# A change to a kernel

A Trainium2 kernel in Tile for eight cores. Each change is traced through the code before it is run; then its result is given, and at the end why.

## The inputs

From the reference program:

~~~python
D_MODEL = 1024
BATCH = 1
SEQ = 1024
DEPTH = 1
CHUNK = 64
Q_BLOCK = 128
PLE_DIM = 256
GLA_HEADS = 4
GLA_DK = D_MODEL // 8
GLA_DV = D_MODEL // 4
GLA_LOWRANK = 16
GLA_TAU = 16.0
SB_HEADS = 8
SB_DH = D_MODEL // 8
GLA_QK = GLA_HEADS * GLA_DK
GLA_V = GLA_HEADS * GLA_DV
SB_W = SB_HEADS * SB_DH
EPS = 1e-6
kernel_name = "hybrid_gla_stickbreak_gated_block"
_drawn_inputs = setup_float32
def setup_float32(seed: int = 0) -> dict:
    key = jax.random.key(0)
    ks = jax.random.split(key, 16)
    d_in = _d_in()
    f32 = jnp.float32
    def nrm(k, shape, fan_in):
        return jax.random.normal(k, shape, f32) * (fan_in ** -0.5)
    def gain(k, shape):
        return 1.0 + 0.05 * jax.random.normal(k, shape, f32)
    return {
        "x": jax.random.normal(ks[0], (BATCH, SEQ, D_MODEL), f32),
        "p": jax.random.normal(ks[1], (DEPTH, BATCH, SEQ, PLE_DIM), f32),
        "g_mix": gain(ks[2], (DEPTH, D_MODEL)),
        "w_in": nrm(ks[3], (DEPTH, D_MODEL, d_in), D_MODEL),
        "w_alpha": nrm(ks[4], (DEPTH, GLA_LOWRANK, GLA_QK), GLA_LOWRANK),
        "b_alpha": 0.5 + 0.1 * jax.random.normal(ks[5], (DEPTH, GLA_QK), f32),
        "g_gla_out": gain(ks[6], (DEPTH, GLA_HEADS, GLA_DV)),
        "w_out_gla": nrm(ks[7], (DEPTH, GLA_V, D_MODEL), GLA_V),
        "w_out_sb": nrm(ks[8], (DEPTH, SB_W, D_MODEL), SB_W),
        "w_out": nrm(ks[9], (DEPTH, D_MODEL, D_MODEL), D_MODEL),
        "g_ple": gain(ks[10], (DEPTH, D_MODEL)),
        "w_ple_gate": nrm(ks[11], (DEPTH, D_MODEL, D_MODEL), D_MODEL),
        "w_ple": nrm(ks[12], (DEPTH, PLE_DIM, D_MODEL), PLE_DIM),
        "g_final": gain(ks[13], (D_MODEL,)),
    }
def setup_float32(seed=0):
    import zlib
    import numpy as np
    out = dict(_drawn_inputs(seed))
    spreads = {}
    factors = {'b_alpha': 4.586, 'g_gla_out': 3.976, 'g_ple': 20.903}
    for name, (base, spread) in spreads.items():
        noise = np.random.default_rng([zlib.crc32(name.encode()), seed]).standard_normal(out[name].shape)
        drawn = base * np.exp(spread * noise) if base else spread * noise
        out[name] = __import__('jax').numpy.asarray(drawn.astype(out[name].dtype))
    for name, factor in factors.items():
        out[name] = (out[name] * factor).astype(out[name].dtype)
    return out
def setup_inputs():
    return {k: jnp.asarray(v).astype(jnp.bfloat16) for k, v in setup_float32(0).items()}
~~~

## The kernel

This version passes the check below. Parts that the changes do not touch are left out, as marked.

~~~python
import numpy as np
import concourse.bass as bass
import concourse.tile as tile
from concourse import libnrt, mybir
from concourse.masks import make_identity
from concourse.kernels.custom_comms.mesh import (
    tile_mesh_allgather_device,
    tile_mesh_alltoall_device,
)
BF = mybir.dt.bfloat16
F16 = mybir.dt.float16
F32 = mybir.dt.float32
ACTF = mybir.ActivationFunctionType
ALU = mybir.AluOpType
GROUPS = [list(range(8))]
EPS = 1e-6
CLAMP = 40.0
OFF_QA, OFF_KA, OFF_VA, OFF_LR, OFF_GA = 0, 512, 1024, 2048, 2064
OFF_QB, OFF_KB, OFF_VB, OFF_GB, OFF_M = 3088, 4112, 5136, 6160, 7184
def input_shard_spec():
    pair = ("core_a", "core_b")
    return {
        "w_alpha": (None, None, pair),
        "b_alpha": (None, pair),
        "g_gla_out": (None, pair, None),
    }
def kernel(tc, ins, outs):
# ... lines 28 to 37 left out
    with ExitStack() as st:
        cp = st.enter_context(tc.sbuf_pool(name="const", bufs=1))
        wp = st.enter_context(tc.sbuf_pool(name="wts", bufs=1))
        big = st.enter_context(tc.sbuf_pool(name="big", bufs=1))
        KB = 1024
        RX, RM, RH, RW, RT = 0, 16 * KB, 48 * KB, 64 * KB, 86 * KB
        RB = 94 * KB
        sp = st.enter_context(tc.sbuf_pool(name="sp", bufs=1))
        sb = st.enter_context(tc.sbuf_pool(name="sb", bufs=3))
        pacc = st.enter_context(tc.psum_pool(name="pacc", bufs=3))
        pz = st.enter_context(tc.psum_pool(name="pz", bufs=4))
        po = st.enter_context(tc.psum_pool(name="po", bufs=1))
        xt = []
        def xload(i):
            t = big.tile([128, 1024], BF, name=f"xt{i}", offset=RX + i * 2 * KB)
            nc.sync.dma_start(out=t[:], in_=x_d[i * 128:(i + 1) * 128, :])
            xt.append(t)
        wnext = [RW]
        def wload(off, n, name):
            t = big.tile([128, 8, n], BF, name=name, offset=wnext[0])
            wnext[0] += 16 * n
            nc.sync.dma_start(out=t[:], in_=w_in[:, :, bass.ds(off, n)])
            return t
        prow = cp.tile([19, 128], BF, name="prow")
        xload(0)
        xload(1)
        nc.gpsimd.dma_start(out=prow[0:8, :], in_=ins["g_mix"][0].rearrange("(k p) -> k p", p=128))
        nc.gpsimd.dma_start(out=prow[8:16, :], in_=ins["g_ple"][0].rearrange("(k p) -> k p", p=128))
        nc.gpsimd.dma_start(out=prow[16:17, :], in_=ins["b_alpha"][:, :])
        nc.gpsimd.dma_start(out=prow[17:19, :], in_=ins["g_gla_out"][0, 0].rearrange("(b p) -> b p", p=128))
# ... lines 68 to 78 left out
        wlr = wp.tile([128, 8, 16], BF, name="wlr")
        nc.sync.dma_start(out=wlr[:], in_=w_in[:, :, OFF_LR:OFF_LR + 16])
        wal = wp.tile([16, 128], BF, name="wal")
        nc.sync.dma_start(out=wal[:], in_=ins["w_alpha"][0])
        wka = wload(OFF_KA + head * 128, 128, "wka")
        wva = wload(OFF_VA + head * 256, 256, "wva")
        wqa = wload(OFF_QA + head * 128, 128, "wqa")
        x_own = sp.tile([128, 1024], BF, name="x_own")
        p_own = sp.tile([128, 256], BF, name="p_own")
        for a in range(2):
            nc.sync.dma_start(out=x_own[a * 64:(a + 1) * 64, :], in_=x_d[bass.ds(pid * 64 + a * 512, 64), :])
            nc.sync.dma_start(out=p_own[a * 64:(a + 1) * 64, :], in_=p_d[bass.ds(pid * 64 + a * 512, 64), :])
        flag_t = nc.inline_tensor(np.tile(np.array([[0.0], [1.0]], np.float32), (4, 128)).reshape(8, 128), name="flagtab")
        flag = cp.tile([128, 1], F32, name="flag")
        nc.sync.dma_start(out=flag[:], in_=flag_t[bass.ds(pid, 1), :].rearrange("o p -> p o"))
        wm = big.tile([128, 8, 2048], BF, name="wm", offset=RM)
        nc.sync.dma_start(out=wm[:], in_=w_in[:, :, OFF_M:OFF_M + 2048])
        def wfull(key, name, k=8, off=None):
            t = wp.tile([128, k, 1024], BF, name=name) if off is None else big.tile([128, k, 1024], BF, name=name, offset=off)
            nc.sync.dma_start(out=t[:], in_=ins[key][0].rearrange("(k p) c -> p k c", p=128))
            return t
        wpl = wfull("w_ple", "wpl", 2)
        wos = wfull("w_out_sb", "wos")
        gfin = cp.tile([128, 1024], BF, name="gfin")
        nc.sync.dma_start(out=gfin[:], in_=ins["g_final"][:].unsqueeze(0).to_broadcast([128, 1024]))
        ident = cp.tile([128, 128], BF, name="ident")
        make_identity(nc, ident[:])
        mhalf = cp.tile([128, 1], F32, name="mhalf")
        nc.gpsimd.memset(mhalf[:], -0.5)
        identf = cp.tile([128, 128], F32, name="identf")
        nc.gpsimd.tensor_copy(out=identf[:], in_=ident[:])
        onesm = cp.tile([128, 128], F32, name="onesm")
        nc.gpsimd.memset(onesm[:], 1.0)
        nc.scalar.preload_act_table_set("sigmoid_and_others")
        ptp = pz.tile([128, 8, 128], BF, name="pt", tag="z")
        nc.tensor.transpose(ptp[:, 0, 0:20][:, 0:19], prow[:], ident[0:19, 0:19])
        pcol = cp.tile([128, 19], F32, name="pcol")
        nc.vector.tensor_copy(out=pcol[:], in_=ptp[:, 0, 0:19])
        gm, gple, bal, gg = pcol[:, 0:8], pcol[:, 8:16], pcol[:, 16:17], pcol[:, 17:19]
        NOSYNC = mybir.DependencyInfo(mybir.DependencyClass.NoSync, mybir.DependencyReason.DATA)
        def after(inst, *prev):
            for q in prev:
                tc.add_manual_dep(inst.ins, q.ins.name, NOSYNC, reason="activation table order")
            return inst
        sig_insts, exp_insts, pre = [], [], []
        def act_el(**kw):
            i = after(nc.scalar.activation(**kw), pre[0])
            exp_insts.append(i)
            return i
        def rms_rs(src, name, n=1024):
            junk = sb.tile([128, 1024], BF, name="junk", bufs=1)
            ss = sb.tile([128, 1], F32, name="ss", bufs=4)
            nc.scalar.activation(out=junk[:], in_=src, func=ACTF.Square, accum_out=ss[:])
            rs = sb.tile([128, 1], F32, name="rs", bufs=4)
            nc.gpsimd.tensor_scalar(out=rs[:], in0=ss[:], scalar1=1.0 / n, scalar2=EPS, op0=ALU.mult, op1=ALU.add)
            nc.gpsimd.tensor_tensor(out=rs[:], in0=rs[:], in1=mhalf[:], op=ALU.pow)
            return rs
        def transpose_to(dst, src, gain):
            pt = pz.tile([128, 8, 128], BF, name="pt", tag="z")
            for k in range(8):
                nc.tensor.transpose(pt[:, k, :], src[:, k * 128:(k + 1) * 128], ident[:])
            if gain is None:
                nc.vector.tensor_copy(out=dst, in_=pt[:])
            else:
                nc.vector.tensor_tensor(out=dst, in0=pt[:], in1=gain.unsqueeze(2).to_broadcast([128, 8, 128]), op=ALU.mult)
        hT = big.tile([128, 8, 1024], BF, name="hT", offset=RH)
        hTo = sp.tile([128, 8, 128], BF, name="hTo")
        def norm_tile(src, dst):
            rs = rms_rs(src[:], "x")
            xn = big.tile([128, 1024], BF, name="xn", offset=RW + 4 * KB)
            nc.vector.tensor_scalar(out=xn[:], in0=src[:], scalar1=rs[:], scalar2=None, op0=ALU.mult)
            transpose_to(dst, xn, gm)
        ssx = cp.tile([128, 8], F32, name="ssx")
        rsn = cp.tile([128, 8], F32, name="rsn")
        rsB = sp.tile([128, 1024], F32, name="rsB")
        def raw_tile(i):
            transpose_to(hT[:, :, i * 128:(i + 1) * 128], xt[i], gm)
            junk = sb.tile([128, 1024], BF, name="junk", bufs=1)
            nc.scalar.activation(out=junk[:], in_=xt[i][:], func=ACTF.Square, accum_out=ssx[:, i:i + 1])
        def rs_half(hf):
            sl = slice(hf * 4, hf * 4 + 4)
            nc.gpsimd.tensor_scalar(out=rsn[:, sl], in0=ssx[:, sl], scalar1=1.0 / 1024, scalar2=EPS, op0=ALU.mult, op1=ALU.add)
            nc.gpsimd.tensor_tensor(out=rsn[:, sl], in0=rsn[:, sl], in1=mhalf[:].to_broadcast([128, 4]), op=ALU.pow)
            dg = sb.tile([128, 4, 128], F32, name="dg", tag="zc", bufs=4)
            nc.gpsimd.tensor_tensor(out=dg[:], in0=identf[:].unsqueeze(1).to_broadcast([128, 4, 128]),
                                    in1=rsn[:, sl].unsqueeze(2).to_broadcast([128, 4, 128]), op=ALU.mult)
            ps = pacc.tile([128, 512], F32, name="acc")
            nc.tensor.matmul(ps[:], lhsT=onesm[:], rhs=dg[:].rearrange("p a b -> p (a b)"), start=True, stop=True)
            nc.vector.tensor_copy(out=rsB[:, hf * 512:(hf + 1) * 512], in_=ps[:])
        def projT(w, col, m, src, lo, n=512):
            ps = pacc.tile([128, 512], F32, name="acc")
            for k in range(8):
                nc.tensor.matmul(ps[:m, :n], lhsT=w[:, k, col:col + m], rhs=src[:, k, lo:lo + n],
                                 start=(k == 0), stop=(k == 7))
            return ps
        xoff = [RX]
        def xtmp(name):
            t = big.tile([128, 512], F32, name=name, offset=xoff[0])
            xoff[0] += 2 * KB
            return t
        def silu_from(ps, rsb, gain, name):
            g = xtmp(name + "_g")
            nc.vector.tensor_tensor(out=g[:], in0=ps, in1=rsb, op=ALU.mult)
            e = xtmp(name + "_e")
            sig_insts.append(nc.scalar.activation(out=e[:], in_=g[:], func=ACTF.Sigmoid))
            r = sp.tile([128, 512], BF, name=name)
            if gain is None:
                nc.gpsimd.tensor_tensor(out=r[:], in0=g[:], in1=e[:], op=ALU.mult)
            else:
                nc.vector.scalar_tensor_tensor(out=r[:], in0=g[:], scalar=gain, in1=e[:], op0=ALU.mult, op1=ALU.mult)
            return r
        scale = 128.0 ** -0.5
        sgb, sga = [], []
        qTb = sp.tile([128, 1024], BF, name="qTb")
        kTb = sp.tile([128, 1024], BF, name="kTb")
        def sb_gate(hf):
            sl = slice(hf * 512, (hf + 1) * 512)
            ps = projT(wgb, 0, 128, hT, hf * 512)
            sgb.append(silu_from(ps[:], rsB[:, sl], None, f"sgb{hf}"))
        def sb_k(hf):
            sl = slice(hf * 512, (hf + 1) * 512)
            ps = projT(wkb, 0, 128, hT, hf * 512)
            nc.vector.tensor_tensor(out=kTb[:, sl], in0=ps[:], in1=rsB[:, sl], op=ALU.mult)
        def sb_q(hf):
            sl = slice(hf * 512, (hf + 1) * 512)
            ps = projT(wqb, 0, 128, hT, hf * 512)
            nc.vector.scalar_tensor_tensor(out=qTb[:, sl], in0=ps[:], scalar=scale, in1=rsB[:, sl], op0=ALU.mult, op1=ALU.mult)
        for i in range(4):
            raw_tile(i)
# ... lines 208 to 215 left out
        ntri = cp.tile([128, 128], F16, name="ntri")
# ... lines 217 to 219 left out
        nones = cp.tile([128, 128], F16, name="nones")
        nc.gpsimd.memset(nones[:], -1.0)
        ones = cp.tile([128, 128], BF, name="ones")
        nc.gpsimd.memset(ones[:], 1.0)
        m01 = cp.tile([128, 128], F16, name="m01")
# ... lines 225 to 227 left out
        mneg = cp.tile([128, 128], BF, name="mneg")
# ... lines 229 to 231 left out
        mpast = cp.tile([128, 4, 128], mybir.dt.int8, name="mpast")
        mfut = cp.tile([128, 4, 128], mybir.dt.int8, name="mfut")
        tm = sb.tile([128, 4, 128], BF, name="tm", tag="q2", bufs=2)
# ... lines 235 to 239 left out
        tm2 = sb.tile([128, 4, 128], BF, name="tm2", tag="q2", bufs=2)
# ... lines 241 to 245 left out
        rmask = cp.tile([128, 8, 64], F32, name="rmask")
        nc.gpsimd.memset(rmask[:], 1.0)
        nc.gpsimd.memset(rmask[:, :, 0:1], 0.0)
        epsb = cp.tile([128, 1], F32, name="epsb")
        nc.gpsimd.memset(epsb[:], EPS)
        oneb = cp.tile([128, 1], F32, name="oneb")
        nc.gpsimd.memset(oneb[:], 1.0)
        hTh = big.tile([128, 8, 512], BF, name="hTh", offset=RT)
        nc.vector.tensor_copy(out=hTh[:], in_=hT[:, :, bass.ds((vpid % 2) * 512, 512)])
        rsBh = sp.tile([128, 512], F32, name="rsBh")
        nc.vector.tensor_copy(out=rsBh[:], in_=rsB[:, bass.ds((vpid % 2) * 512, 512)])
        rsnh = cp.tile([128, 4], F32, name="rsnh")
        nc.vector.tensor_copy(out=rsnh[:], in_=rsn[:, bass.ds((vpid % 2) * 4, 4)])
        for b in range(2):
            ps = projT(wga, b * 128, 128, hTh, 0)
            sga.append(silu_from(ps[:], rsBh[:], gg[:, b:b + 1], f"sga{b}"))
        pre.append(after(nc.scalar.preload_act_table_set("natural_log_exp_and_others"), *sig_insts))
        sb_k(1)
        sb_q(1)
        vb = sp.tile([128, 8, 128], BF, name="vb")
        for b2 in range(2):
            ps = pacc.tile([128, 512], F32, name="acc")
            for bb in range(4):
                b = b2 * 4 + bb
                for k in range(8):
                    nc.tensor.matmul(ps[:, bb * 128:(bb + 1) * 128], lhsT=hT[:, k, b * 128:(b + 1) * 128],
                                     rhs=wvb[:, k, :], start=(k == 0 and bb == 0), stop=(k == 7), skip_group_check=True)
            nc.vector.tensor_tensor(out=vb[:, b2 * 4:b2 * 4 + 4, :], in0=ps[:].rearrange("p (a b) -> p a b", b=128),
                                    in1=rsn[:, b2 * 4:b2 * 4 + 4].unsqueeze(2).to_broadcast([128, 4, 128]), op=ALU.mult)
        sendB = sp.tile([128, 8, 128], BF, name="sendB")
        sendA = sp.tile([128, 8, 128], BF, name="sendA")
        for g in range(2):
            oT = po.tile([128, 512], F32, name="oT")
            lacc = sb.tile([128, 512], F16, name="lacc", tag="lacc", bufs=2)
            nc.gpsimd.memset(lacc[:], 0.0)
            jmax = 4 * g + 3
            for j in range(jmax, -1, -1):
# ... lines 283 to 286 left out
                z = pz.tile([128, 512], F32, name="z", tag="z")
                kj = kTb[:, j * 128:(j + 1) * 128]
                nc.tensor.matmul(z[:, :n], lhsT=kj, rhs=qTb[:, t0:t0 + n], start=True, stop=True, skip_group_check=True)
                zc = sb.tile([128, 512], F32, name="zc", tag="zc", bufs=4)
# ... lines 291 to 293 left out
                L = sb.tile([128, 512], F16, name="L", tag="L", bufs=3)
# ... lines 295 to 301 left out
                w = sb.tile([128, 512], BF, name="w", tag="w", bufs=2)
                act_el(out=w[:, :n], in_=z[:, :n], func=ACTF.Exp)
                if j > 0:
                    nc.gpsimd.tensor_tensor(out=lacc[:, o0:o0 + n], in0=lacc[:, o0:o0 + n], in1=L[:, :n], op=ALU.add)
                nc.tensor.matmul(oT[:, o0:o0 + n], lhsT=vb[:, j, :], rhs=w[:, :n], start=(j == jmax), stop=(j == 0),
                                 skip_group_check=True)
            s = sgb[g]
            nc.vector.tensor_tensor(out=sendB[:, :, g * 64:64 + g * 64], in0=oT[:].rearrange("p (s t) -> p s t", t=64),
                                    in1=s[:].rearrange("p (s t) -> p s t", t=64), op=ALU.mult)
        recvB = big.tile([128, 8, 128], BF, name="recvB", offset=RB)
        tile_mesh_alltoall_device(tc, recvB[:], sendB[:], replica_groups=GROUPS)
        def softplus_neg(u, bias):
            xoff[0] = RX
            ny = xtmp("ny")
            nc.vector.tensor_scalar(out=ny[:], in0=u, scalar1=-1.0, scalar2=bias, op0=ALU.mult, op1=ALU.add)
            zc = xtmp("nzc")
            nc.vector.tensor_scalar(out=zc[:], in0=ny[:], scalar1=CLAMP, scalar2=None, op0=ALU.min)
            act_el(out=zc[:], in_=zc[:], func=ACTF.Exp)
            act_el(out=zc[:], in_=zc[:], func=ACTF.Ln, bias=oneb[:])
            spt = xtmp("spt")
            nc.vector.tensor_tensor(out=spt[:], in0=zc[:], in1=ny[:], op=ALU.max)
            return spt
        nbal = cp.tile([128, 1], F32, name="nbal")
        nc.gpsimd.tensor_scalar(out=nbal[:], in0=bal, scalar1=-1.0, scalar2=None, op0=ALU.mult)
        ps = projT(wlr, 0, 16, hTh, 0)
        lrT = sp.tile([16, 512], BF, name="lrT")
        nc.vector.tensor_tensor(out=lrT[:], in0=ps[:16, :], in1=rsBh[:16, :], op=ALU.mult)
        ups = pacc.tile([128, 512], F32, name="acc")
        nc.tensor.matmul(ups[:], lhsT=wal[:], rhs=lrT[:], start=True, stop=True)
        spt = softplus_neg(ups[:], nbal[:])
        cs = big.tile([128, 8, 64], F32, name="cs", offset=RX + 8 * KB)
# ... lines 333 to 335 left out
        eb = sp.tile([128, 8, 64], F32, name="eb")
        enb = sp.tile([128, 8, 64], F32, name="enb")
# ... lines 338 to 341 left out
        ctot = cp.tile([128, 8], F32, name="ctot")
        nc.vector.tensor_copy(out=ctot[:], in_=cs[:, :, 63])
        cinc = cp.tile([128, 9], F32, name="cinc")
        nc.vector.memset(cinc[:, 0:1], 0.0)
        onesf = cp.tile([128, 8], F32, name="onesf")
# ... lines 347 to 349 left out
        dpre = cp.tile([128, 8], F32, name="dpre")
        act_el(out=dpre[:], in_=cinc[:, 0:8], func=ACTF.Exp, scale=-1.0 / 16)
        ebr = big.tile([128, 512], F32, name="ebr", offset=RX + 10 * KB)
        enbr = big.tile([128, 512], F32, name="enbr", offset=RX + 12 * KB)
# ... lines 354 to 356 left out
        kd = sp.tile([128, 512], BF, name="kd")
        ki = sp.tile([128, 512], BF, name="ki")
        nc.vector.tensor_tensor(out=kd[:], in0=kps[:], in1=enbr[:], op=ALU.mult)
        nc.vector.tensor_tensor(out=ki[:], in0=kps[:], in1=ebr[:], op=ALU.mult)
        ke = sp.tile([128, 8, 64], BF, name="ke")
# ... lines 362 to 364 left out
        keT = sp.tile([128, 2, 4, 128], BF, name="keT")
        nc.gpsimd.memset(keT[:], 0.0)
        ptk = pz.tile([128, 8, 128], BF, name="pt", tag="z")
        for b in range(4):
            nc.tensor.transpose(ptk[:, b, :], ke2[:, b * 128:(b + 1) * 128], ident[:])
        for cc in range(2):
            nc.vector.tensor_copy(out=keT[cc * 64:(cc + 1) * 64, cc], in_=ptk[cc * 64:(cc + 1) * 64, 0:4, :])
        va = sp.tile([128, 4, 256], BF, name="va")
        for b2 in range(2):
            ps = pacc.tile([128, 512], F32, name="acc")
            for bb in range(2):
                b = b2 * 2 + bb
                for k in range(8):
                    nc.tensor.matmul(ps[:, bb * 256:(bb + 1) * 256], lhsT=hTh[:, k, b * 128:(b + 1) * 128],
                                     rhs=wva[:, k, :], start=(k == 0 and bb == 0), stop=(k == 7), skip_group_check=True)
            for bb in range(2):
# ... lines 381 to 383 left out
        Sb = sp.tile([128, 9, 256], BF, name="Sb")
        for c2 in range(4):
            kv = pacc.tile([128, 512], F32, name="acc")
            for cc in range(2):
                nc.tensor.matmul(kv[:, cc * 256:(cc + 1) * 256], lhsT=keT[:, cc, c2, :],
                                 rhs=va[:, c2, :], start=True, stop=True, skip_group_check=True)
            for cc in range(2):
                n = c2 * 2 + cc
                Sn = sb.tile([128, 256], F32, name="Sn", bufs=3)
                if n == 0:
                    nc.vector.tensor_copy(out=Sn[:], in_=kv[:, 0:256])
                else:
                    nc.vector.scalar_tensor_tensor(out=Sn[:], in0=Sf[0][:], scalar=eb[:, n, 63:64],
                                                   in1=kv[:, cc * 256:(cc + 1) * 256], op0=ALU.mult, op1=ALU.add)
                nc.gpsimd.tensor_copy(out=Sb[:, n + 1, :], in_=Sn[:])
                Sf[0] = Sn
        st_all = sp.tile([128, 8, 256], BF, name="st_all")
        st_mine = sp.tile([128, 256], BF, name="st_mine")
        nc.gpsimd.tensor_copy(out=st_mine[:], in_=Sb[:, 8, :])
        tile_mesh_allgather_device(tc, st_all[:], st_mine[:], "R p f -> S p R f", replica_groups=GROUPS)
        qps = projT(wqa, 0, 128, hTh, 0)
        qd = sp.tile([128, 512], BF, name="qd")
        qi = sp.tile([128, 512], BF, name="qi")
        qD = sp.tile([128, 8, 64], BF, name="qD")
        nc.vector.scalar_tensor_tensor(out=qd[:], in0=qps[:], scalar=scale, in1=ebr[:], op0=ALU.mult, op1=ALU.mult)
        nc.vector.scalar_tensor_tensor(out=qi[:], in0=qps[:], scalar=scale, in1=enbr[:], op0=ALU.mult, op1=ALU.mult)
        nc.vector.tensor_tensor(out=qD[:], in0=qd[:].rearrange("p (a b) -> p a b", b=64),
                                in1=dpre[:].unsqueeze(2).to_broadcast([128, 8, 64]), op=ALU.mult)
        attn = sp.tile([128, 4, 128], BF, name="attn")
        nc.gpsimd.memset(attn[:], 0.0)
        for (kk, qq, mm) in ((kd, qd, mpast), (ki, qi, mfut)):
            pp = pacc.tile([128, 512], F32, name="acc")
            for b in range(4):
                nc.tensor.matmul(pp[:, b * 128:(b + 1) * 128], lhsT=kk[:, b * 128:(b + 1) * 128],
                                 rhs=qq[:, b * 128:(b + 1) * 128], start=True, stop=True, skip_group_check=True)
            nc.vector.copy_predicated(out=attn[:].rearrange("p a b -> p (a b)"),
                                      mask=mm[:].rearrange("p a b -> p (a b)"), data=pp[:])
        s8 = sp.tile([128, 256], BF, name="s8")
        nc.vector.tensor_scalar(out=s8[:].unsqueeze(1), in0=st_all[:, bass.ds((vpid // 2) * 2, 1), :], scalar1=flag[:], scalar2=None, op0=ALU.mult)
        ops = []
        sq = []
        for b in range(2):
            o = pacc.tile([128, 512], F32, name="acc")
# ... lines 427 to 429 left out
            for n in range(1, 8):
                nc.tensor.matmul(o[:, n * 64:(n + 1) * 64], lhsT=Sb[:, n, b * 128:(b + 1) * 128],
                                 rhs=qd[:, n * 64:(n + 1) * 64], start=False, stop=False, skip_group_check=True)
            nc.tensor.matmul(o[:], lhsT=s8[:, b * 128:(b + 1) * 128], rhs=qD[:].rearrange("p a b -> p (a b)"),
                             start=False, stop=True, skip_group_check=True)
            q2 = sb.tile([128, 512], BF, name="q2", bufs=2)
            nc.scalar.activation(out=q2[:], in_=o[:], func=ACTF.Square)
            of = sb.tile([128, 512], F32, name="of", tag="t32", bufs=4)
            nc.vector.tensor_tensor(out=of[:], in0=o[:], in1=sga[b][:], op=ALU.mult)
            ops.append(of)
            sq.append(q2)
        ssp = pacc.tile([128, 512], F32, name="acc")
        for b in range(2):
            nc.tensor.matmul(ssp[:], lhsT=ones[:], rhs=sq[b][:], start=(b == 0), stop=(b == 1))
        rsg = sb.tile([128, 512], F32, name="rsg", tag="t32", bufs=4)
        act_el(out=rsg[:], in_=ssp[:], func=ACTF.Ln, scale=1.0 / 256, bias=epsb[:])
        act_el(out=rsg[:], in_=rsg[:], func=ACTF.Exp, scale=-0.5)
        for b in range(2):
            nc.vector.tensor_tensor(out=sendA[:, :, b * 64:(b + 1) * 64], in0=ops[b][:].rearrange("p (s t) -> p s t", t=64),
                                    in1=rsg[:].rearrange("p (s t) -> p s t", t=64), op=ALU.mult)
        recvA = big.tile([128, 8, 128], BF, name="recvA", offset=RB + 2 * KB)
        tile_mesh_alltoall_device(tc, recvA[:], sendA[:], replica_groups=GROUPS)
        norm_tile(x_own, hTo[:])
        sm = big.tile([128, 4, 512], BF, name="sm", offset=RW + 8 * KB)
        for q in (2, 3, 0, 1):
            ps = pacc.tile([128, 512], F32, name="acc")
            for k in range(8):
                nc.tensor.matmul(ps[:], lhsT=hTo[:, k, :], rhs=wm[:, k, q * 512:(q + 1) * 512], start=(k == 0), stop=(k == 7))
            nc.vector.tensor_copy(out=sm[:, q, :], in_=ps[:])
        pT = sp.tile([128, 2, 128], BF, name="pT")
        pt = pz.tile([128, 8, 128], BF, name="pt", tag="z")
        for k in range(2):
            nc.tensor.transpose(pt[:, k, :], p_own[:, k * 128:(k + 1) * 128], ident[:])
        nc.vector.tensor_copy(out=pT[:], in_=pt[:, 0:2, :])
        ple = big.tile([128, 1024], BF, name="ple", offset=RW + 20 * KB)
        for hf in range(2):
            ps = pacc.tile([128, 512], F32, name="acc")
# ... lines 467 to 469 left out
        wo = wfull("w_out", "wo", off=RH)
        wog = wfull("w_out_gla", "wog", off=RX)
        wpg = wfull("w_ple_gate", "wpg", off=RM)
        rA = big.tile([128, 4, 2, 2, 64], BF, name="rA", offset=RT)
# ... lines 474 to 478 left out
        mg = big.tile([128, 1024], BF, name="mg", offset=RW + 12 * KB)
        mgT = big.tile([128, 8, 128], BF, name="mgT", offset=RW + 14 * KB)
        uT = big.tile([128, 8, 128], BF, name="uT", offset=RW + 18 * KB)
        t2s = []
        for hf in range(2):
            sl = slice(hf * 512, (hf + 1) * 512)
            pb = pacc.tile([128, 512], F32, name="acc")
            for k in range(8):
                nc.tensor.matmul(pb[:], lhsT=recvB[:, k, :], rhs=wos[:, k, sl], start=(k == 0), stop=(k == 7))
            t2 = sb.tile([128, 512], F32, name="t2", tag="t32", bufs=4)
            nc.vector.tensor_tensor(out=t2[:], in0=pb[:], in1=sm[:, 2 + hf, :], op=ALU.mult)
            t2s.append(t2)
        for hf in range(2):
            sl = slice(hf * 512, (hf + 1) * 512)
            pa = pacc.tile([128, 512], F32, name="acc")
            for k in range(8):
                h, b = k // 2, k % 2
                nc.tensor.matmul(pa[:], lhsT=rA[:, h, b, :, :].rearrange("p a t -> p (a t)"), rhs=wog[:, k, sl],
                                 start=(k == 0), stop=(k == 7))
            t1 = sb.tile([128, 512], F32, name="t1", tag="t32", bufs=4)
            nc.vector.tensor_tensor(out=t1[:], in0=pa[:], in1=sm[:, hf, :], op=ALU.mult)
            nc.vector.tensor_tensor(out=mg[:, sl], in0=t1[:], in1=t2s[hf][:], op=ALU.add)
        def transpose_half(dst, src, hf, gain):
            pt = pz.tile([128, 8, 128], BF, name="pt", tag="z")
            for k in range(4):
                nc.tensor.transpose(pt[:, k, :], src[:, (hf * 4 + k) * 128:(hf * 4 + k + 1) * 128], ident[:])
            if gain is None:
                nc.vector.tensor_copy(out=dst[:, hf * 4:hf * 4 + 4, :], in_=pt[:, 0:4, :])
            else:
                nc.vector.tensor_tensor(out=dst[:, hf * 4:hf * 4 + 4, :], in0=pt[:, 0:4, :],
                                        in1=gain[:, hf * 4:hf * 4 + 4].unsqueeze(2).to_broadcast([128, 4, 128]), op=ALU.mult)
        def two_half_mm(srcT, src, w, gain):
            ps = [pz.tile([128, 512], F32, name="z", tag="z") for _ in range(2)]
            for kh in range(2):
                transpose_half(srcT, src, kh, gain)
                for hf in range(2):
                    for k in range(kh * 4, kh * 4 + 4):
                        nc.tensor.matmul(ps[hf][:], lhsT=srcT[:, k, :], rhs=w[:, k, hf * 512:(hf + 1) * 512],
                                         start=(k == 0), stop=(k == 7), skip_group_check=True)
            return ps
        x1 = big.tile([128, 1024], F32, name="x1", offset=RW)
        xb = big.tile([128, 1024], BF, name="xb", offset=RW + 16 * KB)
        x2 = big.tile([128, 1024], F32, name="x2", offset=RW + 4 * KB)
        ps = two_half_mm(mgT, mg, wo, None)
        for hf in range(2):
            sl = slice(hf * 512, (hf + 1) * 512)
            nc.vector.tensor_tensor(out=xb[:, sl], in0=ps[hf][:], in1=x_own[:, sl], op=ALU.add)
            nc.vector.tensor_tensor(out=x1[:, sl], in0=ps[hf][:], in1=x_own[:, sl], op=ALU.add)
        rs = rms_rs(x1[:], "x1")
        ps = two_half_mm(uT, xb, wpg, gple)
        s2 = cp.tile([128, 2], F32, name="s2")
        for hf in range(2):
            sl = slice(hf * 512, (hf + 1) * 512)
            e = sb.tile([128, 512], F32, name="sig", tag="t32", bufs=4)
            nc.scalar.activation(out=e[:], in_=ps[hf][:], func=ACTF.Sigmoid, scale=rs[:])
            nc.vector.tensor_tensor(out=e[:], in0=e[:], in1=ple[:, sl], op=ALU.mult)
            nc.vector.tensor_tensor(out=x2[:, sl], in0=e[:], in1=x1[:, sl], op=ALU.add)
            junk = sb.tile([128, 1024], BF, name="junk", bufs=1)
            nc.scalar.activation(out=junk[:, 0:512], in_=x2[:, sl], func=ACTF.Square, accum_out=s2[:, hf:hf + 1])
        ss2 = cp.tile([128, 1], F32, name="ss2")
        nc.vector.tensor_tensor(out=ss2[:], in0=s2[:, 0:1], in1=s2[:, 1:2], op=ALU.add)
        rs2 = cp.tile([128, 1], F32, name="rs2")
        nc.gpsimd.tensor_scalar(out=rs2[:], in0=ss2[:], scalar1=1.0 / 1024, scalar2=EPS, op0=ALU.mult, op1=ALU.add)
        nc.gpsimd.tensor_tensor(out=rs2[:], in0=rs2[:], in1=mhalf[:], op=ALU.pow)
        yo = big.tile([128, 1024], BF, name="yo", offset=RT + 6 * KB)
        for hf in range(2):
            sl = slice(hf * 512, (hf + 1) * 512)
            nc.vector.scalar_tensor_tensor(out=yo[:, sl], in0=x2[:, sl], scalar=rs2[:], in1=gfin[:, sl], op0=ALU.mult, op1=ALU.mult)
        yall = big.tile([128, 8, 1024], BF, name="yall", offset=RM + 16 * KB)
        o4 = out[0].rearrange("(a r j) d -> a j r d", a=2, j=64)
        with tc.collective(replica_groups=GROUPS, shared_outs=[yall[:]], sems=2) as cc:
            for arm in tc.SwitchCoreId([mybir.EngineType.Pool], n=128):
                r = arm.logical % 8
                node0 = arm.logical - r
# ... lines 553 to 573 left out
~~~

## The check

Each version is built for the chip and then run in the instruction-level simulator with its race detector on. The run must end, and the outputs must be finite and agree with the reference within bounds. A version can fail by a data race, a semaphore race, a deadlock, NaN or inf, wrong values, a read of memory that it has not written, or a refusal by the build. The simulator fills memory that was never written with NaN and refuses most reads of bytes that still belong to an earlier tile. Tile gives a tile its slot at its first write; tiles of one tag take their slots in the order in which the code first writes them, while other ready work may be reordered; a deadlock over slots is found when the kernel is built.

## Change 1, to the kernel above

~~~diff
--- before.py
+++ after.py
@@ -58,13 +58,11 @@
             wnext[0] += 16 * n
             nc.sync.dma_start(out=t[:], in_=w_in[:, :, bass.ds(off, n)])
             return t
-        prow = cp.tile([19, 128], BF, name="prow")
+        pm = cp.tile([8, 128], BF, name="pm")
+        prow = cp.tile([11, 128], BF, name="prow")
         xload(0)
+        nc.sync.dma_start(out=pm[:], in_=ins["g_mix"][0].rearrange("(k p) -> k p", p=128))
         xload(1)
-        nc.gpsimd.dma_start(out=prow[0:8, :], in_=ins["g_mix"][0].rearrange("(k p) -> k p", p=128))
-        nc.gpsimd.dma_start(out=prow[8:16, :], in_=ins["g_ple"][0].rearrange("(k p) -> k p", p=128))
-        nc.gpsimd.dma_start(out=prow[16:17, :], in_=ins["b_alpha"][:, :])
-        nc.gpsimd.dma_start(out=prow[17:19, :], in_=ins["g_gla_out"][0, 0].rearrange("(b p) -> b p", p=128))
         xload(2)
         xload(3)
         wgb = wload(OFF_GB + pid * 128, 128, "wgb")
@@ -83,6 +81,9 @@
         wka = wload(OFF_KA + head * 128, 128, "wka")
         wva = wload(OFF_VA + head * 256, 256, "wva")
         wqa = wload(OFF_QA + head * 128, 128, "wqa")
+        nc.sync.dma_start(out=prow[0:8, :], in_=ins["g_ple"][0].rearrange("(k p) -> k p", p=128))
+        nc.sync.dma_start(out=prow[8:9, :], in_=ins["b_alpha"][:, :])
+        nc.sync.dma_start(out=prow[9:11, :], in_=ins["g_gla_out"][0, 0].rearrange("(b p) -> b p", p=128))
         x_own = sp.tile([128, 1024], BF, name="x_own")
         p_own = sp.tile([128, 256], BF, name="p_own")
         for a in range(2):
@@ -110,11 +111,12 @@
         onesm = cp.tile([128, 128], F32, name="onesm")
         nc.gpsimd.memset(onesm[:], 1.0)
         nc.scalar.preload_act_table_set("sigmoid_and_others")
-        ptp = pz.tile([128, 8, 128], BF, name="pt", tag="z")
-        nc.tensor.transpose(ptp[:, 0, 0:20][:, 0:19], prow[:], ident[0:19, 0:19])
-        pcol = cp.tile([128, 19], F32, name="pcol")
-        nc.vector.tensor_copy(out=pcol[:], in_=ptp[:, 0, 0:19])
-        gm, gple, bal, gg = pcol[:, 0:8], pcol[:, 8:16], pcol[:, 16:17], pcol[:, 17:19]
+        def rows_to_cols(rows, n, name):
+            pt = pz.tile([128, 8, 128], BF, name="pt", tag="z")
+            nc.tensor.transpose(pt[:, 0, 0:(n + 1) // 2 * 2][:, 0:n], rows[:], ident[0:n, 0:n])
+            c = cp.tile([128, n], F32, name=name)
+            nc.vector.tensor_copy(out=c[:], in_=pt[:, 0, 0:n])
+            return c
         NOSYNC = mybir.DependencyInfo(mybir.DependencyClass.NoSync, mybir.DependencyReason.DATA)
         def after(inst, *prev):
             for q in prev:
@@ -203,6 +205,7 @@
             sl = slice(hf * 512, (hf + 1) * 512)
             ps = projT(wqb, 0, 128, hT, hf * 512)
             nc.vector.scalar_tensor_tensor(out=qTb[:, sl], in0=ps[:], scalar=scale, in1=rsB[:, sl], op0=ALU.mult, op1=ALU.mult)
+        gm = rows_to_cols(pm, 8, "gm")
         for i in range(4):
             raw_tile(i)
         rs_half(0)
@@ -250,6 +253,8 @@
         nc.gpsimd.memset(epsb[:], EPS)
         oneb = cp.tile([128, 1], F32, name="oneb")
         nc.gpsimd.memset(oneb[:], 1.0)
+        pcol = rows_to_cols(prow, 11, "pcol")
+        gple, bal, gg = pcol[:, 0:8], pcol[:, 8:9], pcol[:, 9:11]
         hTh = big.tile([128, 8, 512], BF, name="hTh", offset=RT)
         nc.vector.tensor_copy(out=hTh[:], in_=hT[:, :, bass.ds((vpid % 2) * 512, 512)])
         rsBh = sp.tile([128, 512], F32, name="rsBh")
@@ -263,7 +268,7 @@
         sb_k(1)
         sb_q(1)
         vb = sp.tile([128, 8, 128], BF, name="vb")
-        for b2 in range(2):
+        def sb_v(b2):
             ps = pacc.tile([128, 512], F32, name="acc")
             for bb in range(4):
                 b = b2 * 4 + bb
@@ -274,7 +279,7 @@
                                     in1=rsn[:, b2 * 4:b2 * 4 + 4].unsqueeze(2).to_broadcast([128, 4, 128]), op=ALU.mult)
         sendB = sp.tile([128, 8, 128], BF, name="sendB")
         sendA = sp.tile([128, 8, 128], BF, name="sendA")
-        for g in range(2):
+        def sb_attend(g):
             oT = po.tile([128, 512], F32, name="oT")
             lacc = sb.tile([128, 512], F16, name="lacc", tag="lacc", bufs=2)
             nc.gpsimd.memset(lacc[:], 0.0)
@@ -308,8 +313,14 @@
             s = sgb[g]
             nc.vector.tensor_tensor(out=sendB[:, :, g * 64:64 + g * 64], in0=oT[:].rearrange("p (s t) -> p s t", t=64),
                                     in1=s[:].rearrange("p (s t) -> p s t", t=64), op=ALU.mult)
-        recvB = big.tile([128, 8, 128], BF, name="recvB", offset=RB)
-        tile_mesh_alltoall_device(tc, recvB[:], sendB[:], replica_groups=GROUPS)
+        sm = big.tile([128, 4, 512], BF, name="sm", offset=RW + 8 * KB)
+        def m_proj(q):
+            ps = pacc.tile([128, 512], F32, name="acc")
+            for k in range(8):
+                nc.tensor.matmul(ps[:], lhsT=hTo[:, k, :], rhs=wm[:, k, q * 512:(q + 1) * 512], start=(k == 0), stop=(k == 7))
+            nc.vector.tensor_copy(out=sm[:, q, :], in_=ps[:])
+        sb_v(0)
+        sb_attend(0)
         def softplus_neg(u, bias):
             xoff[0] = RX
             ny = xtmp("ny")
@@ -369,6 +380,7 @@
             nc.tensor.transpose(ptk[:, b, :], ke2[:, b * 128:(b + 1) * 128], ident[:])
         for cc in range(2):
             nc.vector.tensor_copy(out=keT[cc * 64:(cc + 1) * 64, cc], in_=ptk[cc * 64:(cc + 1) * 64, 0:4, :])
+        sb_v(1)
         va = sp.tile([128, 4, 256], BF, name="va")
         for b2 in range(2):
             ps = pacc.tile([128, 512], F32, name="acc")
@@ -401,6 +413,9 @@
         st_mine = sp.tile([128, 256], BF, name="st_mine")
         nc.gpsimd.tensor_copy(out=st_mine[:], in_=Sb[:, 8, :])
         tile_mesh_allgather_device(tc, st_all[:], st_mine[:], "R p f -> S p R f", replica_groups=GROUPS)
+        sb_attend(1)
+        recvB = big.tile([128, 8, 128], BF, name="recvB", offset=RB)
+        tile_mesh_alltoall_device(tc, recvB[:], sendB[:], replica_groups=GROUPS)
         qps = projT(wqa, 0, 128, hTh, 0)
         qd = sp.tile([128, 512], BF, name="qd")
         qi = sp.tile([128, 512], BF, name="qi")
@@ -418,6 +433,9 @@
                                  rhs=qq[:, b * 128:(b + 1) * 128], start=True, stop=True, skip_group_check=True)
             nc.vector.copy_predicated(out=attn[:].rearrange("p a b -> p (a b)"),
                                       mask=mm[:].rearrange("p a b -> p (a b)"), data=pp[:])
+        norm_tile(x_own, hTo[:])
+        m_proj(2)
+        m_proj(3)
         s8 = sp.tile([128, 256], BF, name="s8")
         nc.vector.tensor_scalar(out=s8[:].unsqueeze(1), in0=st_all[:, bass.ds((vpid // 2) * 2, 1), :], scalar1=flag[:], scalar2=None, op0=ALU.mult)
         ops = []
@@ -449,13 +467,8 @@
                                     in1=rsg[:].rearrange("p (s t) -> p s t", t=64), op=ALU.mult)
         recvA = big.tile([128, 8, 128], BF, name="recvA", offset=RB + 2 * KB)
         tile_mesh_alltoall_device(tc, recvA[:], sendA[:], replica_groups=GROUPS)
-        norm_tile(x_own, hTo[:])
-        sm = big.tile([128, 4, 512], BF, name="sm", offset=RW + 8 * KB)
-        for q in (2, 3, 0, 1):
-            ps = pacc.tile([128, 512], F32, name="acc")
-            for k in range(8):
-                nc.tensor.matmul(ps[:], lhsT=hTo[:, k, :], rhs=wm[:, k, q * 512:(q + 1) * 512], start=(k == 0), stop=(k == 7))
-            nc.vector.tensor_copy(out=sm[:, q, :], in_=ps[:])
+        m_proj(0)
+        m_proj(1)
         pT = sp.tile([128, 2, 128], BF, name="pT")
         pt = pz.tile([128, 8, 128], BF, name="pt", tag="z")
         for k in range(2):
@@ -488,62 +501,88 @@
             t2 = sb.tile([128, 512], F32, name="t2", tag="t32", bufs=4)
             nc.vector.tensor_tensor(out=t2[:], in0=pb[:], in1=sm[:, 2 + hf, :], op=ALU.mult)
             t2s.append(t2)
+        qs = [slice(q * 256, (q + 1) * 256) for q in range(4)]
+        def banks():
+            return [pz.tile([128, 512], F32, name="z", tag="z") for _ in range(2)]
+        def quarter(ps, q):
+            return ps[q // 2][:, (q % 2) * 256:(q % 2) * 256 + 256]
+        def mm(ps, q, ks, lhs, w, fresh):
+            for k in ks:
+                nc.tensor.matmul(quarter(ps, q), lhsT=lhs(k), rhs=w[:, k, qs[q]],
+                                 start=(fresh and k == 0 and q % 2 == 0), stop=(k == 7), skip_group_check=True)
+        def transpose_q(dst, src, q, gain):
+            pt = pacc.tile([128, 2, 128], BF, name="ptq", tag="acc")
+            for k in range(2):
+                nc.tensor.transpose(pt[:, k, :], src[:, (q * 2 + k) * 128:(q * 2 + k + 1) * 128], ident[:])
+            if gain is None:
+                nc.scalar.copy(out=dst[:, q * 2:q * 2 + 2, :], in_=pt[:])
+            else:
+                nc.vector.tensor_tensor(out=dst[:, q * 2:q * 2 + 2, :], in0=pt[:],
+                                        in1=gain[:, q * 2:q * 2 + 2].unsqueeze(2).to_broadcast([128, 2, 128]), op=ALU.mult)
+        def chained(ps, srcT, src, w, gain, fresh, done):
+            L = lambda k: srcT[:, k, :]
+            for q in range(4):
+                mm(ps, q, (0, 1), L, w, fresh)
+            transpose_q(srcT, src, 2, gain)
+            for q in range(4):
+                mm(ps, q, (2, 3), L, w, fresh)
+            transpose_q(srcT, src, 3, gain)
+            for q in range(2):
+                mm(ps, q, (4, 5), L, w, fresh)
+            for q in range(2):
+                mm(ps, q, (6, 7), L, w, fresh)
+                done(q)
+            for q in range(2, 4):
+                mm(ps, q, (4, 5, 6, 7), L, w, fresh)
+                done(q)
+        x1 = banks()
         for hf in range(2):
-            sl = slice(hf * 512, (hf + 1) * 512)
-            pa = pacc.tile([128, 512], F32, name="acc")
-            for k in range(8):
-                h, b = k // 2, k % 2
-                nc.tensor.matmul(pa[:], lhsT=rA[:, h, b, :, :].rearrange("p a t -> p (a t)"), rhs=wog[:, k, sl],
-                                 start=(k == 0), stop=(k == 7))
-            t1 = sb.tile([128, 512], F32, name="t1", tag="t32", bufs=4)
-            nc.vector.tensor_tensor(out=t1[:], in0=pa[:], in1=sm[:, hf, :], op=ALU.mult)
-            nc.vector.tensor_tensor(out=mg[:, sl], in0=t1[:], in1=t2s[hf][:], op=ALU.add)
-        def transpose_half(dst, src, hf, gain):
-            pt = pz.tile([128, 8, 128], BF, name="pt", tag="z")
-            for k in range(4):
-                nc.tensor.transpose(pt[:, k, :], src[:, (hf * 4 + k) * 128:(hf * 4 + k + 1) * 128], ident[:])
-            if gain is None:
-                nc.vector.tensor_copy(out=dst[:, hf * 4:hf * 4 + 4, :], in_=pt[:, 0:4, :])
-            else:
-                nc.vector.tensor_tensor(out=dst[:, hf * 4:hf * 4 + 4, :], in0=pt[:, 0:4, :],
-                                        in1=gain[:, hf * 4:hf * 4 + 4].unsqueeze(2).to_broadcast([128, 4, 128]), op=ALU.mult)
-        def two_half_mm(srcT, src, w, gain):
-            ps = [pz.tile([128, 512], F32, name="z", tag="z") for _ in range(2)]
-            for kh in range(2):
-                transpose_half(srcT, src, kh, gain)
-                for hf in range(2):
-                    for k in range(kh * 4, kh * 4 + 4):
-                        nc.tensor.matmul(ps[hf][:], lhsT=srcT[:, k, :], rhs=w[:, k, hf * 512:(hf + 1) * 512],
-                                         start=(k == 0), stop=(k == 7), skip_group_check=True)
-            return ps
-        x1 = big.tile([128, 1024], F32, name="x1", offset=RW)
+            nc.tensor.matmul(x1[hf][:], lhsT=ident[:], rhs=x_own[:, hf * 512:(hf + 1) * 512], start=True, stop=False,
+                             skip_group_check=True)
         xb = big.tile([128, 1024], BF, name="xb", offset=RW + 16 * KB)
         x2 = big.tile([128, 1024], F32, name="x2", offset=RW + 4 * KB)
-        ps = two_half_mm(mgT, mg, wo, None)
-        for hf in range(2):
-            sl = slice(hf * 512, (hf + 1) * 512)
-            nc.vector.tensor_tensor(out=xb[:, sl], in0=ps[hf][:], in1=x_own[:, sl], op=ALU.add)
-            nc.vector.tensor_tensor(out=x1[:, sl], in0=ps[hf][:], in1=x_own[:, sl], op=ALU.add)
-        rs = rms_rs(x1[:], "x1")
-        ps = two_half_mm(uT, xb, wpg, gple)
-        s2 = cp.tile([128, 2], F32, name="s2")
-        for hf in range(2):
-            sl = slice(hf * 512, (hf + 1) * 512)
-            e = sb.tile([128, 512], F32, name="sig", tag="t32", bufs=4)
-            nc.scalar.activation(out=e[:], in_=ps[hf][:], func=ACTF.Sigmoid, scale=rs[:])
-            nc.vector.tensor_tensor(out=e[:], in0=e[:], in1=ple[:, sl], op=ALU.mult)
-            nc.vector.tensor_tensor(out=x2[:, sl], in0=e[:], in1=x1[:, sl], op=ALU.add)
+        x2g = big.tile([128, 1024], F32, name="x2g", offset=RW)
+        yo = big.tile([128, 1024], BF, name="yo", offset=RT + 6 * KB)
+        s1 = cp.tile([128, 4], F32, name="s1")
+        s2 = cp.tile([128, 4], F32, name="s2")
+        def sumsq(src, acc):
             junk = sb.tile([128, 1024], BF, name="junk", bufs=1)
-            nc.scalar.activation(out=junk[:, 0:512], in_=x2[:, sl], func=ACTF.Square, accum_out=s2[:, hf:hf + 1])
-        ss2 = cp.tile([128, 1], F32, name="ss2")
-        nc.vector.tensor_tensor(out=ss2[:], in0=s2[:, 0:1], in1=s2[:, 1:2], op=ALU.add)
-        rs2 = cp.tile([128, 1], F32, name="rs2")
-        nc.gpsimd.tensor_scalar(out=rs2[:], in0=ss2[:], scalar1=1.0 / 1024, scalar2=EPS, op0=ALU.mult, op1=ALU.add)
-        nc.gpsimd.tensor_tensor(out=rs2[:], in0=rs2[:], in1=mhalf[:], op=ALU.pow)
-        yo = big.tile([128, 1024], BF, name="yo", offset=RT + 6 * KB)
-        for hf in range(2):
-            sl = slice(hf * 512, (hf + 1) * 512)
-            nc.vector.scalar_tensor_tensor(out=yo[:, sl], in0=x2[:, sl], scalar=rs2[:], in1=gfin[:, sl], op0=ALU.mult, op1=ALU.mult)
+            nc.scalar.activation(out=junk[:, 0:256], in_=src, func=ACTF.Square, scale=1.0 / 32, accum_out=acc)
+        def rsqrt4(parts, name):
+            t = cp.tile([128, 1], F32, name=name)
+            nc.vector.tensor_reduce(out=t[:], in_=parts[:], op=ALU.add, axis=mybir.AxisListType.X)
+            nc.vector.tensor_scalar(out=t[:], in0=t[:], scalar1=EPS, scalar2=-0.5, op0=ALU.add, op1=ALU.pow)
+            return t
+        def x1_done(q):
+            nc.vector.tensor_copy(out=xb[:, qs[q]], in_=quarter(x1, q))
+            sumsq(quarter(x1, q), s1[:, q:q + 1])
+            if q >= 2:
+                transpose_q(uT, xb, q - 2, gple)
+        with tc.manual_schedule(engines={mybir.EngineType.PE}):
+            pa = banks()
+            for q in range(4):
+                mm(pa, q, range(8), lambda k: rA[:, k // 2, k % 2, :, :].rearrange("p a t -> p (a t)"), wog, True)
+                c = slice((q % 2) * 256, (q % 2) * 256 + 256)
+                t1 = sb.tile([128, 256], F32, name="t1", bufs=2)
+                nc.vector.tensor_tensor(out=t1[:], in0=quarter(pa, q), in1=sm[:, q // 2, c], op=ALU.mult)
+                nc.vector.tensor_tensor(out=mg[:, qs[q]], in0=t1[:], in1=t2s[q // 2][:, c], op=ALU.add)
+                if q >= 2:
+                    transpose_q(mgT, mg, q - 2, None)
+            chained(x1, mgT, mg, wo, None, False, x1_done)
+            pg = banks()
+            rs1 = rsqrt4(s1, "rs1")
+            def gate_done(q):
+                e = sb.tile([128, 256], F32, name="e", bufs=2)
+                nc.scalar.activation(out=e[:], in_=quarter(pg, q), func=ACTF.Sigmoid, scale=rs1[:])
+                nc.vector.tensor_tensor(out=e[:], in0=e[:], in1=ple[:, qs[q]], op=ALU.mult)
+                nc.vector.tensor_tensor(out=x2[:, qs[q]], in0=e[:], in1=quarter(x1, q), op=ALU.add)
+                sumsq(x2[:, qs[q]], s2[:, q:q + 1])
+                eng = nc.vector if q == 3 else nc.gpsimd
+                eng.tensor_tensor(out=x2g[:, qs[q]], in0=x2[:, qs[q]], in1=gfin[:, qs[q]], op=ALU.mult)
+            chained(pg, uT, xb, wpg, gple, True, gate_done)
+        rs2 = rsqrt4(s2, "rs2")
+        nc.vector.tensor_scalar(out=yo[:, 0:512], in0=x2g[:, 0:512], scalar1=rs2[:], scalar2=None, op0=ALU.mult)
+        nc.scalar.mul(out=yo[:, 512:1024], in_=x2g[:, 512:1024], mul=rs2[:])
         yall = big.tile([128, 8, 1024], BF, name="yall", offset=RM + 16 * KB)
         o4 = out[0].rearrange("(a r j) d -> a j r d", a=2, j=64)
         with tc.collective(replica_groups=GROUPS, shared_outs=[yall[:]], sems=2) as cc:
~~~

### Trace

1. The hunks, in order.
   - Rows: `prow` shrinks from [19,128] to [11,128], `pm` [8,128] is new in `cp`, and the four loads move from gpsimd to sync.
   - `rows_to_cols` replaces the single transpose. It takes one "z" bank per call, and a `cp` column tile is returned as `c`.
   - `gm` is made before the `raw_tile` loop; `pcol` is made before `hTh`.
   - `sb_v` and `sb_attend` become functions, with calls (0), (0), (1), (1) spread out. The alltoall of `recvB` moves behind the allgather.
   - `sm` and `m_proj` are declared early. `norm_tile`, `m_proj(2)` and `m_proj(3)` come before `s8`; 0 and 1 come after the `recvA` exchange.
   - The tail is quartered: `x1`, `pa` and `pg` use two "z" banks each, transposes use tag "acc", `x2g` sits at RW, and `s1`, `s2`, `rs1`, `rs2`, `t1` and `e` (bufs=2) are in use. PE work, except the two identity matmuls into `x1`, is inside `manual_schedule`.

2. Row loads. `g_ple` fills rows 0:8, `b_alpha` 8:9 and `g_gla_out` 9:11. `pcol[:, 0:8]`, `[:, 8:9]` and `[:, 9:11]` match. For n=11 the PSUM slice is `0:12` cut to `0:11`. The old count of 19 was also odd, so the half-word after the last element is the only extra output, and it is not read. Every column has a writer before its first use: `gg` in the sga loop, `bal` in `nbal`, `gple` in the tail.

3. `gm` itself changed kind. Before it was `pcol[:, 0:8]`, an AP. Now it is the tile `c`, and `transpose_to` calls `gain.unsqueeze(2)` on it. Everywhere else printed, `unsqueeze` is called on an indexed operand, as in `identf[:].unsqueeze(1)`. Whether a tile object has that method is not printed, so this remains open and is not counted.

4. Does an early `norm_tile` overwrite live weights? `xn` occupies RW+4..6 KiB and `sm` RW+8..12 KiB. The weights at RW are last read by `sb_gate(1)`, the sga loop, `sb_k(1)`, `sb_q(1)`, `sb_v(1)`, the `va` loop, the left-out `kps` line and `qps = projT(wqa, ...)`, all written before `norm_tile`. `wm` is read by `m_proj(1)` before `wpg` takes RM. Tile orders the reuse of these bytes by the recorded accesses. Closed.

5. Attention split. `sb_attend(0)` has jmax=3, so it reads `vb` blocks 3..0, written by `sb_v(0)`. `sb_attend(1)` has jmax=7 and reads 7..0; `sb_v(1)` comes before it. `sendB` columns 0:64 and 64:128 are both written before the alltoall. The single `po` bank is released by the first call's last multiply. Every core issues the same collective order. Closed.

6. Slots of tag "z" in the tail (4 banks). First writes: `x1[0]`, `x1[1]`, `pa[0]`, `pa[1]`, `pg[0]`, `pg[1]`. `x1` lives until `gate_done(3)`. `pa` is last read by the q=3 `t1` multiply, before any `pg` matmul. Could `pg` wait for `x1`, which waits for `pg`? Slots come from a pool of free ones, and the two `pa` banks are free by then. "acc" holds transient transposes only. No cycle.

7. Written bits. For `pa`, q=0 k=0 starts and clears the bank; q=1 k=0 does not start and finds columns 256:512 clear, so it overwrites. q=2 and q=3 repeat this in bank 1. For `x1`, the identity matmul with `start=True` covers all 512 columns, so every later matmul adds. For `pg`, `chained` with fresh=True starts at q=0 and q=2 only. The Trainium skill's PSUM page says a matmul without `first_mm` overwrites a clear bit and adds on a set one, which gives the wanted sums.

8. Reads of one quarter beside writes of the next. The `t1` multiply reads bank 0 while q=1 writes the same bank. Tile serializes two engines on one bank of one tensor, so the q=1 matmuls wait. The same holds for `x1_done` and `gate_done`.

9. Transposes. `mgT` quarters 0 and 1 are made at q=2 and q=3; `chained` makes 2 and 3 before k=4..7. For `uT`, `x1_done(2)` and `x1_done(3)` make 0 and 1. All k are covered before use, and each quarter starts 256·q columns in, agreeing with `(q * 2 + k) * 128`.

10. Arithmetic. `Square` with scale 1/32 sums x²/1024; the four parts give the mean, then +EPS and power -0.5. `x2g` is x2·gfin and the last step multiplies by rs2, the same product as before. GpSimd reads only SBUF `x2` and `gfin`. Each VectorE instruction has at most one PSUM tensor. Closed.

11. SBUF total. Is there room for `t1` and `e`? Both carry new tags in `sb`, 256 F32 = 1024 B, two slots each: +4096 B. Tag "t32" stays at 4 × 2048 for `of`, `rsg` and `t2`, so nothing shrinks there. Removing the SBUF `x1` frees nothing, since `big` is bounded by `recvA`, ending at RB+4 KiB = 98 KiB.

12. Bytes per partition before the change, printed tiles only.
    - `big`: 100352.
    - `wp`: wlr 256, wal 256, wpl 4096, wos 16384 = 20992.
    - `sp`: x_own 2048, p_own 512, hTo 2048, rsB 4096, sgb and sga 4096, qTb and kTb 4096, rsBh 2048, vb 2048, sends 4096, lrT 1024, eb and enb 4096, kd, ki and ke 3072, keT 2048, va 2048, Sb 4608, st_all 4096, st_mine 512, qd, qi and qD 3072, attn 1024, s8 512, pT 512 = 51712.
    - `sb`: junk 2048, zc 8192, lacc 2048, L 3072, w 2048, q2 2048, t32 8192, Sn 3072 = 30720, plus `ss` and `rs`, at least 32.
    - `cp`: unpadded, gfin and rmask 4096, five 128×2-byte masks 1280, mpast and mfut 1024, identf and onesm 1024, ident 256, prow 256, small columns about 324 = about 8260.
    
    Sum: about 212068. With 32-byte rounding of the small tiles it is about 212576.

13. The limit: the Trainium skill's SBUF page gives 224 KiB active less 16 KiB of descriptor scratch, about 208 KiB = 212992 B. The passing kernel fits with under 1 KiB spare. Left-out lines can only add tiles.

14. After the change: +4096 in `sb`, and in `cp` +256 for `pm` and a few tens of bytes for `gm`, `s1` and `rs1` less the narrower `pcol` and `ss2`. The total is at least about 216400 B, some 3.4 KB above 212992. All pools are entered on one `ExitStack`, so none is given back before the tail. Moving the row loads to sync does not lower the total, because the page treats the scratch as reserved.

15. Weighing. The dataflow, bank and ordering questions closed; the untested `gm` method would also end in a refusal. The space total is met at build time and on every schedule. Its uncertainty is the exact limit, which the page gives as approximate, and the pool accounting. The forecast is a refusal by the build for lack of SBUF space.

Verdict before the run: the build refuses it (chance of passing: 35 in 100).

### Result

The version was refused by the build.

~~~text
ValueError: Not enough space for pool "sb" with 34.25 kb per partition, max_allocated=0 in MemoryType.SB. There was 30.21875 kb per partition left
Pool allocated at kernel.py:56
~~~

## Trying a fix

Steps 11 to 14 found it: "sb" needs 34.25 KB with `t1` and `e`, against 30.21875 KB left. Lending both `t32` slots saves 4 KB, still 32 bytes short at 30.25 KB. `rms_rs` now has one printed call, so single `ss` and `rs` slots save another 192 bytes.

~~~diff
--- before.py
+++ after.py
@@ -130,7 +130,7 @@
         def rms_rs(src, name, n=1024):
             junk = sb.tile([128, 1024], BF, name="junk", bufs=1)
-            ss = sb.tile([128, 1], F32, name="ss", bufs=4)
+            ss = sb.tile([128, 1], F32, name="ss", bufs=1)
             nc.scalar.activation(out=junk[:], in_=src, func=ACTF.Square, accum_out=ss[:])
-            rs = sb.tile([128, 1], F32, name="rs", bufs=4)
+            rs = sb.tile([128, 1], F32, name="rs", bufs=1)
             nc.gpsimd.tensor_scalar(out=rs[:], in0=ss[:], scalar1=1.0 / n, scalar2=EPS, op0=ALU.mult, op1=ALU.add)
             nc.gpsimd.tensor_tensor(out=rs[:], in0=rs[:], in1=mhalf[:], op=ALU.pow)
@@ -564,5 +564,5 @@
                 mm(pa, q, range(8), lambda k: rA[:, k // 2, k % 2, :, :].rearrange("p a t -> p (a t)"), wog, True)
                 c = slice((q % 2) * 256, (q % 2) * 256 + 256)
-                t1 = sb.tile([128, 256], F32, name="t1", bufs=2)
+                t1 = sb.tile([128, 256], F32, name="t1", tag="t32", bufs=4)
                 nc.vector.tensor_tensor(out=t1[:], in0=quarter(pa, q), in1=sm[:, q // 2, c], op=ALU.mult)
                 nc.vector.tensor_tensor(out=mg[:, qs[q]], in0=t1[:], in1=t2s[q // 2][:, c], op=ALU.add)
@@ -573,5 +573,5 @@
             rs1 = rsqrt4(s1, "rs1")
             def gate_done(q):
-                e = sb.tile([128, 256], F32, name="e", bufs=2)
+                e = sb.tile([128, 256], F32, name="e", tag="t32", bufs=4)
                 nc.scalar.activation(out=e[:], in_=quarter(pg, q), func=ACTF.Sigmoid, scale=rs1[:])
                 nc.vector.tensor_tensor(out=e[:], in0=e[:], in1=ple[:, qs[q]], op=ALU.mult)
~~~

The pool falls to 30.0625 KB, 160 bytes under the space left. In `t32`, the two `t2` tiles stay live until the last `t1` products, and two slots rotate for `t1`; `e` follows when the `t2` slots come free, so no slot cycle forms. The main risk is a fault in the quartered tail that the space refusal hid, such as a bank ordering or a race; the traced bank and written-bit steps make that less likely. Chance of passing: 80 in 100.

The patched version stopped with an error in the simulator.

~~~text
concourse.bass_interp.WorkerFailure: Worker process crashed during simulation: 1 (exit code 1), 2 (exit code 1), 3 (exit code 1), 4 (exit code 1), 5 (exit code 1), 6 (exit code 1), 7 (exit code 1), 8 (exit code 1)
Worker 1 raised NotImplementedError: DVE TensorScalarPtr wait:S[DVE_88]>=121 out=[dt.float32@rs1_1195_set:[[1, 128], [1, 1]]] in=[dt.float32@rs1_1195_set:[[1, 128], [1, 1]], 0.000001, -0.5] op0=AluOpType.add reverse0=False op1=AluOpType.pow reverse1=False apply_transpose=False is_tensor_scalar_addr=False is_scalar_tensor_tensor=False is_tensor_tensor_scan=False negate_second_output=False  update:S[DVE_88]++1 layer=timed_kernel: pow has no VectorE implementation on trn2 (neuron-cc rejects it); use GpSimd
(The other workers' errors are in this exception's `raised`, and on stderr.)
~~~

### A second try, on top of the first

The run shows that the space fault is gone: the build accepted the pools, and a second fault that the refusal had hidden now shows. The message names a VectorE TensorScalarPtr on `rs1` with scalars 0.000001 and -0.5, op0 add and op1 pow, and says that pow has no VectorE implementation on trn2. That is the last `nc.vector.tensor_scalar` in `rsqrt4`, added by change 1; steps 10 and 15 closed its arithmetic without asking which engine can run it. `rsqrt4` also makes `rs2`, so one repair covers both calls. The kernel's other printed pow operations are GpSimd `tensor_tensor` instructions against `mhalf`. The repair can add EPS and then take the power in that form; the preceding `tensor_reduce` can stay on VectorE, because only the power is refused.

~~~diff
--- before.py
+++ after.py
@@ -552,5 +552,6 @@
             t = cp.tile([128, 1], F32, name=name)
             nc.vector.tensor_reduce(out=t[:], in_=parts[:], op=ALU.add, axis=mybir.AxisListType.X)
-            nc.vector.tensor_scalar(out=t[:], in0=t[:], scalar1=EPS, scalar2=-0.5, op0=ALU.add, op1=ALU.pow)
+            nc.gpsimd.tensor_scalar(out=t[:], in0=t[:], scalar1=EPS, scalar2=None, op0=ALU.add)
+            nc.gpsimd.tensor_tensor(out=t[:], in0=t[:], in1=mhalf[:], op=ALU.pow)
             return t
         def x1_done(q):
~~~

Both GpSimd instructions work on [128, 1] SBUF tiles, use forms that the passing kernel already ran, and give the same (mean + EPS) to the power -0.5. No tile is added, so the space total stays. Tile orders the reduce, the two steps and the readers of `rs1` and `rs2`. What remains is the tail after `rs1`, which this run may not have reached: a fault in `gate_done` or the final scaling could still show. Chance of passing: 87 in 100.

The patched version passed the check.

The run confirms that the pools fit and that `rsqrt4` works with its power on GpSimd; the patched version was not run on a chip. The patch cures both faults. It gives up separate `t1` and `e` slots, spare `ss` and `rs` slots, and an all-VectorE `rsqrt4`. "forms that the passing kernel already ran" is too wide: no printed GpSimd `tensor_scalar` there is add-only. The first try held both `t2` tiles until the last `t1` products, but `t2s[0]` is last read at q=1; only `t2s[1]` is read up to q=3. The arithmetic of `rsqrt4` was closed by step 10 alone, not by step 15. One tile for `s1` and `s2` could instead free the last 32 bytes; untested.

## Why change 1 failed

The pools share the SBUF, and each tag without an `offset=` takes its largest tile times its `bufs`; the message gives the demand of `sb` and the space left to it, and the code shows what makes up that demand. Before the change 256 bytes of slack protected the pool: `sb` took 30976 of 31232 bytes. With 32-byte rounding, `cp` then grew by a net 288 bytes: `pm` 256, and `gm`, `s1` and `rs1` 32 each, less 32 for the narrower `pcol` and 32 for `ss2`. Together with the 4096 bytes of the two new tags, and less the 256 bytes of slack, that makes the shortage 4128 bytes.

The second fault has its own rule: on trn2, `pow` has no VectorE implementation. It comes from the simulator's message. Before the change every printed power already ran on GpSimd.

On a chip. The build refuses this version, so no program exists and nothing reaches a chip.

The trace in hindsight. The forecast was right, by the true cause. Steps 11 to 14 decided it. The spare that they put under 1 KiB is 256 bytes by the message and the growth of `cp`.

The doubt in step 3, repeated in step 15, is settled: the patched version keeps `gm` as a bare tile and passes. Step 4 leaned on the left-out `kps` line. Step 10 checked the arithmetic but not the engine of `op1=ALU.pow`, and the first try's run stopped there. Even with enough space, the change would have failed the check.

To carry over. When a rewrite introduces new tags without `offset=` in any SBUF pool, round each slot up to a multiple of 32 bytes, multiply it by its bufs, and set the net sum over all pools against the spare of the passing kernel. Replacing a tile placed in a fixed-offset pool gives nothing back when another tile still sets that pool's end. When an operation moves to another engine, check that this engine implements it: right arithmetic does not show that.
